# A change to a kernel

A Trainium2 kernel in Tile. Each change is traced through the code before it is run; then its result is given, and at the end why.

## The inputs

From the reference program:

~~~python
D_MODEL = 1024
BATCH = 1
SEQ = 512
DEPTH = 2
DEC_BATCH = 8
DEC_SEQ = 1
PAST_LEN = 2048
PAGE_SIZE = 128
EPS = 1e-6
D_A = D_MODEL
CONV_A_W = 3
D_SSM = 2 * D_MODEL
SSM_HEADDIM = 64
H_SSM = D_SSM // SSM_HEADDIM
G_SSM = 8
N_SSM = 128
SSM_CONV_W = 4
SSM_CONV_DIM = D_SSM + 2 * G_SSM * N_SSM
SSD_CHUNK = 128
H_ATT = 16
KV_ATT = 4
HD_ATT = 64
ROT_DIM = HD_ATT // 4
ROPE_THETA = 500000.0
WINDOW = 128
MEM_LEN = 256
X_H = 4
X_HD = D_MODEL // X_H
D_FF = 2816
FFN_CONV_W = 3
N_BRANCH = 3
IN_SIZES = (D_A, D_A, D_A, D_SSM, SSM_CONV_DIM, H_SSM, H_ATT * HD_ATT, KV_ATT * HD_ATT, KV_ATT * HD_ATT, N_BRANCH * D_MODEL)
IN_DIM = sum(IN_SIZES)
kernel_name = 'hybrid_gated_parallel_decoder_step'
~~~

## The kernel

This version passes the check below. Parts that the changes do not touch are left out, as marked.

~~~python
from contextlib import ExitStack
import numpy as np
import concourse.bass as bass
import concourse.bacc as bacc
import concourse.tile as tile
from concourse import bass_utils, mybir
F32 = mybir.dt.float32
F32R = mybir.dt.float32r
AF = mybir.ActivationFunctionType
ALU = mybir.AluOpType
AX = mybir.AxisListType
P = 128
D = 1024
SEQ = 512
NB = 8
DEPTH = 2
HALF = 260
EPS = 1e-6
DFF = 2816
NFF = DFF // P
# ... lines 21 to 26 left out
T_V, T_GB, T_GC, T_Z, T_XS, T_B, T_C, T_DT, T_Q, T_K, T_VV, T_GA, T_GBT, T_GCT = (
# ... lines 28 to 38 left out
C_ID, C_U, C_ST, C_ONE, C_MASK, C_COS, C_SIN, C_SELB, C_SELR = 0, 128, 256, 384, 512, 768, 1288, 1808, 1936
NCST = 1940
SHMASK = [i + 8 if i < 8 else (i - 8 if i < 16 else i) for i in range(32)]
def weave(*streams):
    live = [[g, n, 0] for g, n in streams]
    while live:
        s = min(live, key=lambda v: (v[2] + 0.5) / v[1])
        try:
            next(s[0])
            s[2] += 1
        except StopIteration:
            live.remove(s)
def build(tc, I, O):
# ... lines 52 to 56 left out
    with ExitStack() as es:
        cpool = es.enter_context(tc.tile_pool(name="cst", bufs=1))
# ... lines 59 to 62 left out
        dpool = es.enter_context(tc.tile_pool(name="dr", bufs=3, space=bass.MemoryType.DRAM))
        psd = es.enter_context(tc.tile_pool(name="psd", bufs=2, space=bass.MemoryType.PSUM))
        pss = es.enter_context(tc.tile_pool(name="pss", bufs=4, space=bass.MemoryType.PSUM))
        def C(s, shape=(P, 2, HALF), dt=F32):
            return ckpool.tile(list(shape), dt, tag="ck", name=nm(s))
        def S(s, shape, bufs=2, dt=F32):
            return sm.tile(list(shape), dt, tag=s, name=nm(s), bufs=bufs)
        def M(s, shape, dt=F32):
            return sm.tile(list(shape), dt, tag="m1", name=nm(s), bufs=NM1)
        def LD(s, shape):
            return ldpool.tile(list(shape), F32, tag="ld", name=nm(s))
        def PD():
            return psd.tile([P, 2, 512], F32, tag="pd", name=nm("pd"))
        def PS(shape=(P, 512)):
            return pss.tile(list(shape), F32, tag="ps", name=nm("ps"))
        V = nc.vector
        A = nc.scalar
        G = nc.gpsimd
        PE = nc.tensor
        def act(out, in_, f, **kw):
            return A.activation(out, in_, f, **kw)
        def tt(out, a, b, op):
            return V.tensor_tensor(out=out, in0=a, in1=b, op=op)
        def stt(out, a, s, b, op0, op1):
            return V.scalar_tensor_tensor(out=out, in0=a, scalar=s, in1=b, op0=op0, op1=op1)
        def AV(t, hf=None):
            return t[:, :, :HALF] if hf is None else t[:, hf, :HALF]
        def PV(t, hf=None):
            if len(t.shape) == 2:
                return t[:, 0:256]
            return t[:, :, 0:256] if hf is None else t[:, hf, 0:256]
        def SV(t, hf=None):
            if len(t.shape) == 2:
                return t[:, 256:260]
            return t[:, :, 256:260] if hf is None else t[:, hf, 256:260]
        def QV(t, hf=None, off=0):
# ... lines 99 to 101 left out
        def S8(t, hf=None):
            if hf is None:
                return t.rearrange("p (a b) -> p a b", a=2)
            return t[:, 4 * hf:4 * hf + 4]
        cst = cpool.tile([P, NCST], F32, name="cst")
        nc.sync.dma_start(out=cst, in_=I["cst"])
        ident = cst[:, C_ID:C_ID + P]
# ... lines 109 to 118 left out
        memg = cpool.tile([P, DEPTH, 8], F32, name="memg")
# ... lines 120 to 138 left out
        def dense(ap, xs):
            kt = len(xs)
            ps = PD()
            outs = [(ps[:, hf, :HALF], hf) for hf in range(2)]
            for k0 in range(0, kt, 8):
                k1 = min(kt, k0 + 8)
                mm3(load_w(ap[:, k0:k1], k1 - k0), xs[k0:k1], outs, k0 == 0, k1 == kt)
            return ps
        def window(aps, xs, evac, between=None):
            kt = len(xs)
            ws = [load_tile(ap, kt) for ap in aps]
            for hf in range(2):
                for i, w in enumerate(ws):
                    ps = PS()
                    k = 0
                    for blk in w:
                        mm3(blk, xs[k:k + blk[2]], [(ps[:, :HALF], hf)], k == 0, k + blk[2] == kt)
                        k += blk[2]
                    evac(i, ps, hf)
                    if hf == 1 and i == 0 and between is not None:
                        between()
        def split(x, s, scale=None):
            h = C(s + "h", dt=F32R)
            l = C(s + "l", dt=F32R)
            split_to(h, l, x, scale)
            return h, l
        def split_to(h, l, x, scale=None):
            if scale is None:
                A.copy(h, x)
                tt(l, x, h.bitcast(F32), ALU.subtract)
            else:
                act(h, x, AF.Copy if isinstance(scale, float) else AF.Identity, scale=scale)
                stt(l, x, scale, h.bitcast(F32), ALU.mult, ALU.subtract)
        def rms_fin(r, acc, dim, hf, scale=1.0):
            ps = PD()
            for h in ((0, 1) if hf is None else (hf,)):
                PE.matmul(ps[:, h, :HALF], ones, acc[:, h], start=True, stop=True)
            act(AV(r, hf), AV(ps, hf), AF.Ln, scale=scale / dim, bias=epst)
            act(AV(r, hf), AV(r, hf), AF.Exp, scale=-0.5)
        class Sum:
            def __init__(self):
                self.acc = None
                self.n = {}
            def add(self, x, hf=None):
                if self.acc is None:
                    self.acc = C("acc")
                for h in ((None,) if hf is None else (hf,)):
                    first = not self.n.get(h if h is not None else 0)
                    if first:
                        act(AV(self.acc, h), x, AF.Square)
                    else:
                        sq = C("sq")
                        act(AV(sq, h), x, AF.Square)
# ... lines 192 to 198 stand in the diff
                if mg[m] is None:
                    mg[m] = C("mg")
                v = ps[:, :HALF] if hf is not None else AV(ps)
                act(AV(mg[m], hf), v, AF.Identity, scale=gain(m))
                sums.add(v, hf)
# ... lines 204 to 210 stand in the diff
            sq2 = Sum()
            def finish(hf):
                rms_fin(r, sums.acc, D, hf)
# ... lines 214 to 229 stand in the diff
            for m in range(8):
                G.dma_start(out=keep[:, m], in_=mg[m])
            yield
            return mg, sp, r2
        def drain(gen):
            while True:
                try:
                    next(gen)
                except StopIteration as e:
                    return e.value
        def load_x(src, k):
            t = C("x")
            nc.sync.dma_start(out=t, in_=src[:, k])
# ... lines 243 to 263 stand in the diff
            for mb in range(2):
                for hf in range(2):
                    PE.matmul(ps[:, 256 + mb:257 + mb], sums[:, hf, mb * P:(mb + 1) * P], ones[:, 0:1],
                              start=(hf == 0), stop=(hf == 1))
# ... lines 268 to 273 stand in the diff
                    h, l, nk = load_w(I["w_xk"][L, 2 * q + i], 8)
                    ps = PD()
                    for k in range(8):
# ... lines 277 to 285 stand in the diff
                    h, l, nk = load_w(I["w_xv"][L, ch, kq].rearrange("p a (b c) -> p (a b) c", c=P), 8)
                    for i in range(2):
                        k = 2 * kq + i
                        hv = h[:, 4 * i:4 * i + 4].rearrange("p a b -> p (a b)")
                        lv = l[:, 4 * i:4 * i + 4].rearrange("p a b -> p (a b)")
                        for mb in range(2):
# ... lines 292 to 303 stand in the diff
            return mkd, mvd
# ... lines 305 to 311 stand in the diff
            nc.sync.dma_start(out=prm, in_=I["prm"][L])
            def pc(name, i=0, n=1):
                o = PO[name] + i
                return prm[:, o:o + n]
            hw = cpool.tile([P, 160], F32, tag="hw", name=f"hw{L}")
            V.tensor_scalar(hw, prm[:, PO["ssmw"]:PO["ssmw"] + 160], 0.5, None, ALU.mult)
            hf_ = cpool.tile([P, 88], F32, tag="hf", name=f"hf{L}")
            V.tensor_scalar(hf_, prm[:, PO["ffnw"]:PO["ffnw"] + 88], 0.5, None, ALU.mult)
            hg = cpool.tile([P, 16], F32, tag="hg", name=f"hg{L}")
            V.tensor_scalar(hg, pc("ssmnorm", 0, 16), 0.5, None, ALU.mult)
            an = cpool.tile([P, 1], F32, tag="an", name=f"an{L}")
            act(an[32:64], prm[32:64, PO["alog"]:PO["alog"] + 1], AF.Exp)
            def sw(k, j):
# ... lines 325 to 340 stand in the diff
            dd = C("dd", (64, 2, HALF))
            act(dd, ps[:64, :, :HALF], AF.Identity, bias=prm[:64, PO["dtb"]:PO["dtb"] + 1])
            na = C("na", (64, 2, HALF))
            stt(na, dd, -1.0, dd, ALU.mult, ALU.min)
            e = C("e", (64, 2, HALF))
            act(e, na, AF.Exp)
# ... lines 347 to 380 left out
            cstok = S("cstok", (P, 4, 32), 1)
# ... lines 382 to 384 left out
            cd = S("cd", (P, 4, 32), 1)
# ... lines 386 to 391 left out
            csd = dpool.tile([32, 512], F32, tag="csd", name=nm("csd"))
# ... lines 393 to 429 left out
            def sample_attention():
# ... lines 431 to 484 left out
            def prompt_attention():
                def scores(p, i):
# ... lines 487 to 489 left out
                    mx = S("mx", (P, 2, 2, 2))
                    sE = {}
                    for rp in range(2):
# ... lines 493 to 498 left out
                        for ei in range(2):
                            t = C("sE", (P, 2, 256))
                            sE[rp, ei] = t
                            for ri in range(2):
                                V.tensor_tensor_reduce(
                                    out=t[:, ri, :nk], in0=sT[ei][:, ri, :nk], in1=mk, scale=1.0,
                                    scalar=pc("sink", p * 8 + rp * 4 + ei * 2 + ri), op0=ALU.add, op1=ALU.max,
                                    accum_out=mx[:, rp, ei, ri:ri + 1])
                    return k0, nk, mx, sE
                def soft(p, i, st):
                    k0, nk, mx, sE = st
# ... lines 510 to 515 left out
                    sums = S("sums", (P, 2, 2, 2))
                    for rp in range(2):
                        for ei in range(2):
                            for ri in range(2):
                                act(sE[rp, ei][:, ri, :nk], sE[rp, ei][:, ri, :nk], AF.Exp,
                                    bias=nmx[:, rp, ei, ri:ri + 1], accum_out=sums[:, rp, ei, ri:ri + 1])
# ... lines 522 to 529 left out
                def transp(p, i, st):
                    k0, nk, mx, sE = st
                    PT = {}
# ... lines 533 to 544 left out
                def values(p, i, st, PT):
                    k0, nk, mx, sE = st
                    nkb = nk // P
                    op = PS((P, 4, P))
                    for kb in range(nkb):
                        blk = (k0 // P) + kb
                        for ei in range(2):
                            PE.matmul(op[ei * 64:(ei + 1) * 64].rearrange("p a b -> p (a b)"),
                                      vtok[blk // 2][:, blk % 2, p, ei * 64:(ei + 1) * 64],
                                      PT[ei, kb].rearrange("p a b -> p (a b)"), start=(kb == 0), stop=(kb == nkb - 1))
                    for rr in range(4):
# ... lines 556 to 574 stand in the diff
            gb_s = M("gb_s", (P, 8, 8))
            ya = []
            def conv_branch():
                for m in range(8):
                    ps = win(T_V + m)
                    va = C("va")
                    A.copy(va, AV(ps))
                    yield
                    ps = win(T_GC + m)
                    pb = C("pb", (P, 514))
                    G.memset(pb[:, 0:2], 0.0)
                    tt(QV(pb, None, 2), PV(va), PV(ps), ALU.mult)
                    tt(S8(sta[:, m, 2]), SV(va), SV(ps), ALU.mult)
                    c = C("cv", (P, 512))
                    act(c, pb[:, 2:514], AF.Identity, scale=pc("conva", 16 + m))
                    for k in range(2):
                        stt(c, pb[:, k:k + SEQ], pc("conva", k * 8 + m), c, ALU.mult, ALU.add)
                    G.tensor_copy(psa[:, m], pb[:, 512:514])
                    yield
                    ps = win(T_GB + m)
                    yt = C("ya")
                    tt(PV(yt), QV(c), PV(ps), ALU.mult)
# ... lines 597 to 603 stand in the diff
            cvb = M("cvb", (P, 8, 8))
            for k in range(3):
                dst = cva if k == 0 else cvb
                tt(dst, sta[:, :, k], pc("conva", 8 * k, 8).unsqueeze(2).to_broadcast([P, 8, 8]), ALU.mult)
                if k:
                    tt(cva, cva, cvb, ALU.add)
            tt(cva, cva, gb_s, ALU.mult)
            for m in range(8):
                V.tensor_copy(SV(ya[m]), S8(cva[:, m]))
            def gate(t):
                ps = win(t)
                th = C("gt")
# ... lines 616 to 624 stand in the diff
                mix.append(mt)
                if m < 7:
                    th = gate(T_GA + m + 1)
            th = gate(T_GCT)
            ocs = [split(t, "o") for t in oc]
            for m in range(8):
                ps = dense(I["w_attn_out"][L, m], ocs)
                stt(th, th, 1.0, AV(ps), ALU.add, ALU.mult)
                tt(mix[m], mix[m], th, ALU.add)
                if m < 7:
                    th = gate(T_GCT + m + 1)
# ... lines 636 to 642 stand in the diff
                G.memset(pb[:, 0:3], 0.0)
                A.copy(QV(pb, None, 3), PV(ps))
                A.copy(S8(stx[:, j, 3]), SV(ps))
                c = C("cv", (P, 512))
                act(QV(c), PV(ps), AF.Identity, scale=sw(3, 4 * g + j), bias=sb(4 * g + j))
# ... lines 648 to 654 left out
            def ssm_dense(g):
                if g < 8:
# ... lines 657 to 659 left out
                    Bc = conv_tile(T_B + g, g, 2, stx, pst)
                    yield
                    Cc = conv_tile(T_C + g, g, 3, stx, pst)
# ... lines 663 to 670 left out
                if g > 0:
                    zs = []
                    zs_s = M("zs_s", (P, 2, 8))
                    for i in range(2):
                        ps = win(T_Z + 2 * (g - 1) + i)
                        th = C("zt")
                        act(th, AV(ps), AF.Tanh, scale=0.5)
                        stt(th, th, 1.0, AV(ps), ALU.add, ALU.mult)
# ... lines 679 to 703 stand in the diff
                    tt(xd, tp[:, P:3 * P].rearrange("p (a b) -> p a b", a=4),
# ... lines 705 to 746 stand in the diff
                cvs = M("cvs", (P, 4, 8))
                cvt = M("cvt", (P, 4, 8))
                for k in range(4):
                    dst = cvs if k == 0 else cvt
                    tt(dst, stx[:, :, k], hw[:, k * 32 + 4 * g:k * 32 + 4 * g + 4].unsqueeze(2).to_broadcast([P, 4, 8]),
                       ALU.mult)
                    if k:
                        tt(cvs, cvs, cvt, ALU.add)
                tt(cvs, cvs, hw[:, 128 + 4 * g:132 + 4 * g].unsqueeze(2).to_broadcast([P, 4, 8]), ALU.add)
                act(cvt, cvs, AF.Tanh)
                stt(cvs, cvt, 1.0, cvs, ALU.add, ALU.mult)
# ... lines 758 to 764 stand in the diff
                for j in range(4):
                    PE.transpose(tp[:, j], cvs[:, j], ident)
                xst = C("xst", (8, 512))
# ... lines 768 to 770 left out
                xq = M("xq", (P, 16))
                nc.sync.dma_start(out=xq, in_=xsd.rearrange("b (r p) -> (b r) p", p=16))
                ps1 = PS((P, 256))
                PE.matmul(ps1, selb, xst[:, 256:512], start=True, stop=True)
# ... lines 775 to 781 stand in the diff
                    hs = hss[q]
                    ot = C("ot", (P, 4, P))
# ... lines 784 to 790 stand in the diff
                    yield
                ysd = dpool.tile([8, 256], F32, tag="ysd", name=nm("ysd"))
                nc.sync.dma_start(out=ysd.rearrange("b (r p) -> (b r) p", p=16), in_=yss)
                yst = M("yst", (8, 256))
                nc.sync.dma_start(out=yst, in_=ysd)
                samp[g] = (cvs, cvt, yst)
                yield
            def sample_b(g):
                cvs, cvt, yst = samp[g]
                yT = PS((P, 2, 8))
                for j in range(2):
# ... lines 802 to 808 stand in the diff
                    ysum.add(AV(yz[2 * g + j]))
                yield
            gts = []
            def gates():
# ... lines 813 to 830 stand in the diff
            mixs = [None] * 8
            def y_b(m, ps, hf):
                v = AV(ps) if hf is None else ps[:, :HALF]
                g_, x_ = AV(gts[m], hf), AV(mix[m], hf)
                stt(g_, g_, 1.0, AV(rs, hf), ALU.add, ALU.mult)
# ... lines 836 to 843 left out
            keep = dpool.tile([P, 8, 2, HALF], F32, tag="x", name=nm("xd"))
            x, xss, r2 = drain(post(I["w_out"][L], 8, mixs, lambda m: pc("mixpost", m), x_src, keep, 3,
                                    lambda m: pc("xpre", m)))
            x_src = keep
            mkd, mvd = mem_dram
            qx = [C("qx", (P, 512)) for _ in range(8)]
            qxs = M("qxs", (P, 8, 8))
            oxc = [C("ox") for _ in range(8)]
# ... lines 852 to 866 stand in the diff
                    for i in range(2):
                        qb = 2 * q2 + i
# ... lines 869 to 885 stand in the diff
                    for qb in range(4):
                        PE.transpose(tp[:, qb], sE[qb // 2][:, qb % 2, kb * P:(kb + 1) * P], ident)
                    t = C("xPT", (P, 512))
                    if kb:
                        V.tensor_copy(t, tp.rearrange("p a b -> p (a b)"))
# ... lines 891 to 917 stand in the diff
                xst = M("xstat", (NB, 4))
                V.tensor_reduce(xst[:, 0:1], ps1, AX.XY, ALU.max)
                V.tensor_scalar(xst[:, 1:2], xst[:, 0:1], -0.0625, None, ALU.mult)
                pxs = M("pxs", (NB, 2, P))
# ... lines 922 to 964 stand in the diff
                                   lambda m: pc("ffnpre", m)))
            x_src = keep
            stf = C("stf", (P, 22, 2, 8))
            G.dma_start(out=stf, in_=I["st_f"][L])
            G.dma_start(out=O["s_ffn_conv"][L, :, :, 0], in_=stf[:, :, 1])
            fnew = M("fnew", (P, 22, 8))
# ... lines 971 to 973 left out
            uss = [None] * NFF
# ... lines 975 to 1034 left out
            for j in range(8, NFF):
                uss[j] = split(us[j], "u")
            G.dma_start(out=O["p_ffn_conv"][L], in_=psf)
# ... lines 1038 to 1052 stand in the diff
    "p_ssm": (DEPTH, 8, P, 256), "p_swa_k": (DEPTH, 2, P, P), "p_swa_v": (DEPTH, 2, P, P),
    "p_ffn_conv": (DEPTH, P, NFF, 2), "p_mem_k": (DEPTH, 4, P, 2, 256), "p_mem_v": (DEPTH, 256, D),
    "s_conv_a": (DEPTH, P, 8, 2, NB), "s_ssm_conv": (DEPTH, P, 32, 3, NB), "s_ssm": (DEPTH, 8, P, 16, P),
    "s_swa_k": (DEPTH, 2, P, NB, P), "s_swa_v": (DEPTH, P, NB, 256), "s_ffn_conv": (DEPTH, P, NFF, 2, NB),
# ... lines 1057 to 1158 left out
def host_outputs(o):
    y = o["y"]
    t = y.transpose(2, 3, 1, 0).reshape(2, HALF, D)
    yp = np.ascontiguousarray(t[:, :256].reshape(1, SEQ, D))
# ... lines 1163 to 1167 left out
    p_ssm = np.ascontiguousarray(
# ... lines 1169 to 1173 left out
    s_ssm = np.ascontiguousarray(
# ... lines 1175 to 1181 left out
def kernel(**inputs):
    nc = bacc.Bacc("TRN2", target_bir_lowering=False, num_devices=1)
    host = host_inputs(inputs)
    arrays, I, O = {}, {}, {}
    for n, a in host.items():
        arrays["in_" + n] = a
        I[n] = nc.dram_tensor("in_" + n, a.shape, mybir.dt.from_np(a.dtype), kind="ExternalInput").ap()
    for n, s in _OUT_SHAPES.items():
        O[n] = nc.dram_tensor("out_" + n, s, F32, kind="ExternalOutput").ap()
# ... lines 1191 to 1194 left out
~~~

## The check

Each version is built for the chip and then run in the instruction-level simulator with its race detector on. The run must end, and the outputs must be finite and agree with the reference within bounds. A version can fail by a data race, a semaphore race, a deadlock, NaN or inf, wrong values, a read of memory that it has not written, or a refusal by the build. The simulator fills memory that was never written with NaN and refuses most reads of bytes that still belong to an earlier tile. Tile gives a tile its slot at its first write; tiles of one tag take their slots in the order in which the code first writes them, while other ready work may be reordered; a deadlock over slots is found when the kernel is built.

## Change 1, to the kernel above

~~~diff
--- before.py
+++ after.py
@@ -192,7 +192,7 @@
                         tt(AV(self.acc, h), AV(self.acc, h), AV(sq, h), ALU.add)
                 for h in ((0, 1) if hf is None else (hf,)):
                     self.n[h] = True
-        def post(w, kt, xs_, gain, src, keep, nwin, nxt=None):
+        def post(w, kt, xs_, gain, src, keep, nwin, nxt=None, between=None):
             sums = Sum()
             mg = [None] * 8
             def evac(m, ps, hf):
@@ -204,7 +204,14 @@
             for m in range(8 - nwin):
                 evac(m, dense(w[m], xs_), None)
                 yield
-            xo = [load_x(src, m) for m in range(8)]
+            if nxt:
+                xo = [load_x(src, m) for m in range(8)]
+            else:
+                xo = [[None, None] for m in range(8)]
+                for hf in range(2):
+                    for m in range(8):
+                        xo[m][hf] = M("xo", (P, HALF))
+                        nc.sync.dma_start(out=xo[m][hf], in_=src[:, m, hf])
             r = C("r")
             r2 = C("r2") if nxt else None
             sp = [(C("sph", dt=F32R), C("spl", dt=F32R)) for _ in range(8)] if nxt else None
@@ -214,16 +221,20 @@
                 for m in range(8):
                     x = AV(mg[m], hf)
                     tt(x, x, AV(r, hf), ALU.mult)
-                    tt(x, x, AV(xo[m], hf), ALU.add)
+                    tt(x, x, AV(xo[m], hf) if nxt else xo[m][hf], ALU.add)
                     if nxt:
                         split_to(AV(sp[m][0], hf), AV(sp[m][1], hf), x, nxt(m))
                 if nxt:
                     for m in range(8):
                         sq2.add(AV(mg[m], hf), hf)
                     rms_fin(r2, sq2.acc, D, hf)
+            def mid():
+                if between:
+                    between()
+                finish(0)
             if nwin:
                 window([w[m] for m in range(8 - nwin, 8)], xs_, lambda i, ps, hf: evac(8 - nwin + i, ps, hf),
-                       lambda: finish(0))
+                       mid)
                 finish(1)
             else:
                 finish(None)
@@ -243,21 +254,18 @@
             return t
         def memory_kv(L, mkd, mvd):
             sums = None
-            ms = []
+            mem = []
             for q in range(4):
-                t = C("mem", (P, 2, 256))
+                t = LD("mem", (P, 2, 256))
                 nc.sync.dma_start(out=t, in_=I["mem"][:, q])
-                sq = C("msq", (P, 2, 256))
+                sq = LD("msq", (P, 2, 256))
                 act(sq, t, AF.Square)
                 if sums is None:
                     sums = sq
                 else:
                     tt(sums, sums, sq, ALU.add)
-                h = C("mh", (P, 2, 256), F32R)
-                l = C("ml", (P, 2, 256), F32R)
-                for i in range(2):
-                    split_to(h[:, i], l[:, i], t[:, i], memg[:, L, 2 * q + i:2 * q + i + 1])
-                ms += [(h[:, 0], l[:, 0]), (h[:, 1], l[:, 1])]
+                mem.append(t)
+            yield
             ps = PS((P, 512))
             for hf in range(2):
                 PE.matmul(ps[:, 0:256], ones, sums[:, hf], start=(hf == 0), stop=(hf == 1))
@@ -268,6 +276,15 @@
             rm = S("rm", (P, 258), 1)
             act(rm, ps[:, 0:258], AF.Ln, scale=1.0 / D, bias=epst)
             act(rm, rm, AF.Exp, scale=-0.5)
+            yield
+            ms = []
+            for q in range(4):
+                h = C("mh", (P, 2, 256), F32R)
+                l = C("ml", (P, 2, 256), F32R)
+                for i in range(2):
+                    split_to(h[:, i], l[:, i], mem[q][:, i], memg[:, L, 2 * q + i:2 * q + i + 1])
+                ms += [(h[:, 0], l[:, 0]), (h[:, 1], l[:, 1])]
+            yield
             for q in range(4):
                 kt = C("km", (P, 2, 256))
                 for i in range(2):
@@ -277,9 +294,9 @@
                         for n, (a, b) in enumerate(((h, ms[k][0]), (h, ms[k][1]), (l, ms[k][0]))):
                             PE.matmul(ps[:, 0, :256], a[:, k], b, start=(k == 0 and n == 0), stop=(k == 7 and n == 2))
                     tt(kt[:, i], rm[:, 0:256], ps[:, 0, :256], ALU.mult)
+                    yield
                 G.dma_start(out=O["p_mem_k"][L, q], in_=kt)
                 G.dma_start(out=mkd[q], in_=kt)
-                yield
             for ch in range(2):
                 ps = PD()
                 for kq in range(4):
@@ -292,12 +309,12 @@
                             for n, (a, b) in enumerate(((ms[k][0], hv), (ms[k][1], hv), (ms[k][0], lv))):
                                 PE.matmul(ps[:, mb], a[:, mb * P:(mb + 1) * P], b, start=(k == 0 and n == 0),
                                           stop=(k == 7 and n == 2))
+                    yield
                 for mb in range(2):
                     t = C("vm", (P, 512))
                     act(t, ps[:, mb], AF.Copy, scale=rm[:, 256 + mb:257 + mb])
                     G.dma_start(out=O["p_mem_v"][L, mb * P:(mb + 1) * P, ch * 512:(ch + 1) * 512], in_=t)
                     G.dma_start(out=mvd[mb, ch], in_=t)
-                yield
         def mem_scratch():
             mkd = dpool.tile([4, P, 2, 256], F32, tag="mkd", name=nm("mkd"))
             mvd = dpool.tile([2, 2, P, 512], F32, tag="mvd", name=nm("mvd"))
@@ -305,7 +322,8 @@
         x_src = I["x"]
         mem_dram = mem_scratch()
         mkv = memory_kv(0, *mem_dram)
-        next(mkv)
+        for _ in range(3):
+            next(mkv)
         x = [load_x(x_src, k) for k in range(8)]
         for L in range(DEPTH):
             prm = cpool.tile([P, NPRM], F32, tag="prm", name=f"prm{L}")
@@ -325,16 +343,21 @@
                 return hw[:, k * 32 + j:k * 32 + j + 1]
             def sb(j):
                 return hw[:, 128 + j:129 + j]
-            sums = Sum()
-            for k in range(8):
-                sums.add(x[k])
-            r = C("r")
-            rms_fin(r, sums.acc, D, None)
             xin = []
-            for k in range(8):
-                stt(x[k], x[k], pc("mixpre", k), r, ALU.mult, ALU.mult)
-                xin.append(split(x[k], "xi"))
-            drain(mkv)
+            def mixer_input():
+                sums = Sum()
+                for k in range(8):
+                    sums.add(x[k])
+                    if k % 2:
+                        yield
+                r = C("r")
+                rms_fin(r, sums.acc, D, None)
+                yield
+                for k in range(8):
+                    stt(x[k], x[k], pc("mixpre", k), r, ALU.mult, ALU.mult)
+                    xin.append(split(x[k], "xi"))
+                    yield
+            weave((mkv, 17), (mixer_input(), 16))
             def win(t):
                 return dense(I["w_in"][L, t], xin)
             ps = win(T_DT)
@@ -556,19 +579,18 @@
                         A.copy(oc[p * 4 + rr][:, i // 2, (i % 2) * P:(i % 2 + 1) * P], op[:, rr])
                 units = [(p, i) for p in range(2) for i in range(4)]
                 st, pt = {}, {}
-                for n in range(len(units) + 2):
+                for n in range(len(units) + 1):
                     if n < len(units):
                         st[n] = scores(*units[n])
-                        yield
-                    if 1 <= n <= len(units):
+                    yield
+                    if n > 0:
                         pt[n - 1] = transp(*units[n - 1], st[n - 1])
-                        yield
                     if n < len(units):
                         soft(*units[n], st[n])
-                        yield
-                    if 1 <= n <= len(units):
+                    yield
+                    if n > 0:
                         values(*units[n - 1], st[n - 1], pt.pop(n - 1))
-                        yield
+                    yield
             sta = M("sta", (P, 8, 3, 8))
             G.dma_start(out=sta[:, :, 0:2], in_=I["st_a"][L])
             psa = S("psa", (P, 8, 2), 1)
@@ -597,7 +619,12 @@
                     A.copy(S8(gb_s[:, m]), SV(ps))
                     ya.append(yt)
                     yield
-            weave((conv_branch(), 24), (prompt_attention(), 36), (sample_attention(), 20))
+            att = prompt_attention()
+            satt = sample_attention()
+            for n, _ in enumerate(conv_branch()):
+                next(att)
+                if n % 3 == 1:
+                    next(satt, None)
             G.dma_start(out=O["p_conv_a"][L], in_=psa)
             G.dma_start(out=O["s_conv_a"][L], in_=sta[:, :, 1:3])
             cva = M("cva", (P, 8, 8))
@@ -616,9 +643,11 @@
                 act(th, AV(ps), AF.Tanh, scale=0.5)
                 return th
             mix = []
+            next(att, None)
             th = gate(T_GA)
             yas = [split(t, "ya") for t in ya]
             for m in range(8):
+                next(att, None)
                 ps = dense(I["w_a_out"][L, m], yas)
                 mt = C("mix")
                 stt(mt, th, 1.0, AV(ps), ALU.add, ALU.mult)
@@ -636,7 +665,7 @@
             yz = [None] * 16
             ysum = Sum()
             conv = {}
-            hstate = {}
+            zsil = {}
             def conv_tile(t, g, j, stx, pst):
                 ps = win(t)
                 pb = C("pb", (P, 515))
@@ -679,25 +708,33 @@
                         A.copy(S8(zs_s[:, i]), SV(th))
                         zs.append(th)
                         yield
-                    for i in range(2):
-                        y = yz[2 * (g - 1) + i]
-                        tt(PV(y), PV(y), PV(zs[i]), ALU.mult)
-                    hstate[g - 1] = zs_s
+                    zsil[g - 1] = (zs, zs_s)
             def ssd(g):
                 stx, Bc, Cc, xs = conv[g]
                 ys = [C("yz") for i in range(2)]
                 yz[2 * g], yz[2 * g + 1] = ys
-                hprev = None
                 hs4 = slice(4 * g, 4 * g + 4)
-                for c in range(4):
+                E, csb, tok, hst = {}, {}, {}, {}
+                def load(c):
+                    csb[c] = C("csb", (P, 4, P))
+                    nc.sync.dma_start(out=csb[c], in_=bass.AP(
+                        tensor=csd.tensor, offset=csd.offset + 4 * g * 512 + c * P, ap=[[0, P], [512, 4], [1, P]]))
+                def decay(c):
+                    E[c] = C("E", (P, 4, P))
+                    for h in range(4):
+                        act(E[c][:, h], csb[c][:, h], AF.Relu, scale=-1.0,
+                            bias=cstok[:, c, 4 * g + h:4 * g + h + 1])
+                    act(E[c], E[c], AF.Exp, scale=-1.0)
+                    if c > 0:
+                        act(csb[c], csb[c], AF.Exp)
+                def turn(c):
                     cs_ = slice(c * P, (c + 1) * P)
-                    csb = C("csb", (P, 4, P))
-                    G.dma_start(out=csb, in_=bass.AP(tensor=csd.tensor, offset=csd.offset + 4 * g * 512 + c * P,
-                                                     ap=[[0, P], [512, 4], [1, P]]))
                     tp = PS()
                     PE.transpose(tp[:, 0:P], Bc[:, cs_], ident)
                     PE.transpose(tp[:, P:2 * P], xs[0][:, cs_], ident)
                     PE.transpose(tp[:, 2 * P:3 * P], xs[1][:, cs_], ident)
+                    cb = PS((P, P))
+                    PE.matmul(cb, Bc[:, cs_], Cc[:, cs_], start=True, stop=True)
                     Bt = M("Bt", (P, P))
                     A.copy(Bt, tp[:, 0:P])
                     xd = M("xd", (P, 4, 64))
@@ -705,42 +742,49 @@
                        dtok[:, c, hs4].unsqueeze(2).to_broadcast([P, 4, 64]), ALU.mult)
                     xdd = M("xdd", (P, 4, 64))
                     tt(xdd, xd, dec[:, c, hs4].unsqueeze(2).to_broadcast([P, 4, 64]), ALU.mult)
-                    cb = PS((P, P))
-                    PE.matmul(cb, Bc[:, cs_], Cc[:, cs_], start=True, stop=True)
                     cbm = M("cbm", (P, P))
                     tt(cbm, cb, Um, ALU.mult)
-                    E = C("E", (P, 4, P))
-                    for h in range(4):
-                        act(E[:, h], csb[:, h], AF.Relu, scale=-1.0, bias=cstok[:, c, 4 * g + h:4 * g + h + 1])
-                    act(E, E, AF.Exp, scale=-1.0)
-                    tt(E, E, cbm.unsqueeze(1).to_broadcast([P, 4, P]), ALU.mult)
+                    tt(E[c], E[c], cbm.unsqueeze(1).to_broadcast([P, 4, P]), ALU.mult)
                     if c > 0:
-                        act(csb, csb, AF.Exp)
-                        tt(csb, csb, Cc[:, cs_].unsqueeze(1).to_broadcast([P, 4, P]), ALU.mult)
-                    yield
+                        tt(csb[c], csb[c], Cc[:, cs_].unsqueeze(1).to_broadcast([P, 4, P]), ALU.mult)
+                    tok[c] = (Bt, xd, xdd)
+                def outp(c):
+                    cs_ = slice(c * P, (c + 1) * P)
+                    Bt, xd, xdd = tok[c]
                     stp = PS((P, 256))
                     PE.matmul(stp, Bt, xdd.rearrange("p a b -> p (a b)"), start=True, stop=True)
                     yp = PS((P, 2, P))
                     for i in range(2):
                         for q in range(2):
-                            PE.matmul(yp[q * 64:(q + 1) * 64, i], xd[:, 2 * i + q], E[:, 2 * i + q],
+                            PE.matmul(yp[q * 64:(q + 1) * 64, i], xd[:, 2 * i + q], E[c][:, 2 * i + q],
                                       start=True, stop=(c == 0))
                         if c > 0:
                             for q in range(2):
-                                PE.matmul(yp[q * 64:(q + 1) * 64, i], hprev[:, 2 * i + q],
-                                          csb[:, 2 * i + q], start=False, stop=True)
+                                PE.matmul(yp[q * 64:(q + 1) * 64, i], hst[c - 1][:, 2 * i + q],
+                                          csb[c][:, 2 * i + q], start=False, stop=True)
                     hn = M("hst", (P, 4, 64))
                     if c == 0:
                         V.tensor_copy(hn.rearrange("p a b -> p (a b)"), stp)
                     else:
-                        tt(hn, hprev, cd[:, c, hs4].unsqueeze(2).to_broadcast([P, 4, 64]), ALU.mult)
+                        tt(hn, hst[c - 1], cd[:, c, hs4].unsqueeze(2).to_broadcast([P, 4, 64]), ALU.mult)
                         tt(hn, hn, stp.rearrange("p (a b) -> p a b", a=4), ALU.add)
-                    hprev = hn
+                    hst[c] = hn
                     for i in range(2):
                         stt(ys[i][:, c // 2, (c % 2) * P:(c % 2 + 1) * P], xs[i][:, cs_], pc("dvec", 2 * g + i),
                             yp[:, i], ALU.mult, ALU.add)
-                    yield
-                G.dma_start(out=O["p_ssm"][L, g], in_=hprev.rearrange("p a b -> p (a b)"))
+                for n in range(6):
+                    if n == 0:
+                        load(0)
+                    if n < 3:
+                        load(n + 1)
+                    if n < 4:
+                        decay(n)
+                    if n >= 2:
+                        outp(n - 2)
+                    if 1 <= n < 5:
+                        turn(n - 1)
+                    yield
+                G.dma_start(out=O["p_ssm"][L, g], in_=hst[3].rearrange("p a b -> p (a b)"))
             samp = {}
             def sample_a(g):
                 stx = conv[g][0]
@@ -758,7 +802,7 @@
                 hss = []
                 for q in range(4):
                     hs = LD("hs", (P, 4, P))
-                    G.dma_start(out=hs, in_=I["ssm"][L, g, :, 4 * q:4 * q + 4])
+                    nc.sync.dma_start(out=hs, in_=I["ssm"][L, g, :, 4 * q:4 * q + 4])
                     hss.append(hs)
                 yield
                 tp = PS((8, 4, P))
@@ -775,7 +819,6 @@
                 BC = M("BC", (P, 2, P))
                 A.copy(BC.rearrange("p a b -> p (a b)"), ps1)
                 yield
-                yield
                 V.tensor_scalar(xq, xq, dsm[:, g:g + 1], None, ALU.mult)
                 yss = M("yss", (P, 16))
                 for q in range(4):
@@ -784,7 +827,7 @@
                     for i in range(4):
                         act(ot[:, i], BC[:, 0], AF.Copy, scale=xq[:, 4 * q + i:4 * q + i + 1])
                     stt(hs, hs, dsm[:, 8 + g:9 + g], ot, ALU.mult, ALU.add)
-                    nc.sync.dma_start(out=O["s_ssm"][L, g, :, 4 * q:4 * q + 4], in_=hs)
+                    G.dma_start(out=O["s_ssm"][L, g, :, 4 * q:4 * q + 4], in_=hs)
                     tt(ot, hs, BC[:, 1:2].to_broadcast([P, 4, P]), ALU.mult)
                     for i in range(4):
                         act(ot[:, i], ot[:, i], AF.Copy, accum_out=yss[:, 4 * q + i:4 * q + i + 1])
@@ -802,7 +845,10 @@
                     PE.transpose(yT[:, j], yst[:, j * P:(j + 1) * P], ident[:8, :8])
                 for j in range(2):
                     stt(cvt[:, j], cvs[:, j], pc("dvec", 2 * g + j), yT[:, j], ALU.mult, ALU.add)
-                tt(cvt[:, 0:2], cvt[:, 0:2], hstate[g], ALU.mult)
+                zs, zs_s = zsil[g]
+                tt(cvt[:, 0:2], cvt[:, 0:2], zs_s, ALU.mult)
+                for j in range(2):
+                    tt(PV(yz[2 * g + j]), PV(yz[2 * g + j]), PV(zs[j]), ALU.mult)
                 for j in range(2):
                     V.tensor_copy(SV(yz[2 * g + j]), S8(cvt[:, j]))
                 for j in range(2):
@@ -813,18 +859,31 @@
                 for m in range(8):
                     gts.append(gate(T_GBT + m))
                     yield
-            for g in range(10):
-                streams = []
-                if g < 9:
-                    streams.append((ssm_dense(g), 6 if 0 < g < 8 else (4 if g == 0 else 2)))
+            sa_prev = None
+            for g in range(9):
+                tiles = ssm_dense(g)
+                sd = ssd(g - 1) if g else iter(())
+                sa = sample_a(g - 1) if g else iter(())
+                n = 0
+                for n, _ in enumerate(tiles):
+                    next(sd, None)
+                    if n == 0 and sa_prev:
+                        drain(sa_prev)
+                    if n == 2 and g >= 2:
+                        next(sample_b(g - 2))
+                    if n in (0, 1, 3, 4, 5):
+                        next(sa, None)
                 if g == 8:
-                    streams.append((gates(), 8))
-                if 1 <= g <= 8:
-                    streams.append((ssd(g - 1), 8))
-                    streams.append((sample_a(g - 1), 9))
-                if g >= 2:
-                    streams.append((sample_b(g - 2), 1))
-                weave(*streams)
+                    for n, _ in enumerate(gates()):
+                        next(sd, None)
+                        if n != 0:
+                            next(sa, None)
+                        if n == 6:
+                            drain(sa)
+                else:
+                    drain(sd)
+                sa_prev = sa
+            drain(sample_b(7))
             yzs = [split(yz[j], "yz", hg[:, j:j + 1]) for j in range(16)]
             rs = C("rs")
             rms_fin(rs, ysum.acc, 2048, None, 0.25)
@@ -852,15 +911,16 @@
             def xq_evac(m, ps, hf):
                 tt(QV(qx[m], hf), PV(r2, hf), PV(ps, hf), ALU.mult)
                 tt(S8(qxs[:, m], hf), SV(r2, hf), SV(ps, hf), ALU.mult)
-            def xq_dense():
-                window([I["w_xq"][L, m] for m in range(3)], xss, xq_evac)
-                yield
-                for m in range(3, 8):
-                    xq_evac(m, dense(I["w_xq"][L, m], xss), None)
-                    yield
-            def cross_prompt(h, kt_, vt_):
-                mx = S("xmx", (P, 4))
-                sums = S("xsum", (P, 4))
+            st = {}
+            def load_mem(h):
+                kt_ = C("km", (P, 2, 256))
+                nc.sync.dma_start(out=kt_, in_=mkd[h])
+                vt_ = C("vm", (P, 2, 256))
+                for kb in range(2):
+                    nc.sync.dma_start(out=vt_[:, kb], in_=mvd[kb, h // 2, :, (h % 2) * 256:(h % 2) * 256 + 256])
+                st["mem", h] = (kt_, vt_)
+            def p_scores(h):
+                kt_, vt_ = st["mem", h]
                 sE = []
                 for q2 in range(2):
                     ps = PS((P, 2, 256))
@@ -869,17 +929,21 @@
                         for kd in range(2):
                             PE.matmul(ps[:, i], qx[2 * h + kd][:, qb * P:(qb + 1) * P], kt_[:, kd],
                                       start=(kd == 0), stop=(kd == 1))
-                    V.tensor_reduce(mx[:, 2 * q2:2 * q2 + 2], ps, AX.X, ALU.max)
-                    V.tensor_scalar(mx[:, 2 * q2:2 * q2 + 2], mx[:, 2 * q2:2 * q2 + 2], -0.0625, None, ALU.mult)
+                    mx = S("xmx", (P, 2), 4)
+                    sums = S("xsum", (P, 2), 4)
+                    V.tensor_reduce(mx, ps, AX.X, ALU.max)
+                    V.tensor_scalar(mx, mx, -0.0625, None, ALU.mult)
                     t = C("xE", (P, 2, 256))
                     for i in range(2):
-                        act(t[:, i], ps[:, i], AF.Exp, scale=0.0625, bias=mx[:, 2 * q2 + i:2 * q2 + i + 1],
-                            accum_out=sums[:, 2 * q2 + i:2 * q2 + i + 1])
-                    V.reciprocal(sums[:, 2 * q2:2 * q2 + 2], sums[:, 2 * q2:2 * q2 + 2])
+                        act(t[:, i], ps[:, i], AF.Exp, scale=0.0625, bias=mx[:, i:i + 1],
+                            accum_out=sums[:, i:i + 1])
+                    V.reciprocal(sums, sums)
                     for i in range(2):
-                        V.tensor_scalar(t[:, i], t[:, i], sums[:, 2 * q2 + i:2 * q2 + i + 1], None, ALU.mult)
+                        V.tensor_scalar(t[:, i], t[:, i], sums[:, i:i + 1], None, ALU.mult)
                     sE.append(t)
-                    yield
+                st["sE", h] = sE
+            def p_turn(h):
+                sE = st["sE", h]
                 PT = []
                 for kb in range(2):
                     tp = PS((P, 4, P))
@@ -891,27 +955,41 @@
                     else:
                         A.copy(t, tp.rearrange("p a b -> p (a b)"))
                     PT.append(t)
-                yield
+                st["PT", h] = PT
+            def p_out(h):
+                kt_, vt_ = st["mem", h]
+                PT = st["PT", h]
                 for db in range(2):
                     ps = PS()
                     for kb in range(2):
-                        PE.matmul(ps, vt_[kb][:, db * P:(db + 1) * P], PT[kb], start=(kb == 0), stop=(kb == 1))
+                        PE.matmul(ps, vt_[:, kb, db * P:(db + 1) * P], PT[kb], start=(kb == 0), stop=(kb == 1))
                     A.copy(PV(oxc[2 * h + db]), QV(ps))
-                yield
-            def cross_sample(h):
-                kt_, vt_ = [], []
-                ps1 = PS((P, 2, NB))
-                for b in range(NB):
-                    t = LD("xk", (P, 2, 256))
-                    G.dma_start(out=t, in_=I["mem_k"][L, b, :, 2 * h:2 * h + 2])
+            def s_load(name, h, part):
+                lst = []
+                for b in range(4 * part, 4 * part + 4):
+                    t = (LD if name == "mem_k" else C)(name, (P, 2, 256))
+                    if name == "mem_k":
+                        nc.sync.dma_start(out=t, in_=I[name][L, b, :, 2 * h:2 * h + 2])
+                    else:
+                        nc.sync.dma_start(out=t, in_=I[name][L, b, h])
+                    lst.append(t)
+                st[name, h, part] = lst
+            def s_scores(h, part):
+                if part == 0:
+                    st["sc", h] = PS((P, 2, NB))
+                ps1 = st["sc", h]
+                for b in range(4 * part, 4 * part + 4):
+                    t = st["mem_k", h, part][b % 4]
                     for kb in range(2):
                         for i in range(2):
                             PE.matmul(ps1[:, kb, b:b + 1], t[:, i, kb * P:(kb + 1) * P],
                                       qxs[:, 2 * h + i, b:b + 1], start=(i == 0), stop=(i == 1))
-                    if b % 4 == 3:
-                        yield
-                sxs = M("sxs", (P, 2, NB))
-                V.tensor_copy(sxs, ps1)
+                if part:
+                    sxs = M("sxs", (P, 2, NB))
+                    V.tensor_copy(sxs, ps1)
+                    st["sxs", h] = sxs
+            def s_soft(h):
+                sxs = st["sxs", h]
                 ps1 = PS((NB, 2, P))
                 for kb in range(2):
                     PE.transpose(ps1[:, kb], sxs[:, kb], ident)
@@ -922,43 +1000,59 @@
                 act(pxs, ps1, AF.Exp, scale=0.0625, bias=xst[:, 1:2], accum_out=xst[:, 2:3])
                 V.reciprocal(xst[:, 3:4], xst[:, 2:3])
                 V.tensor_scalar(pxs, pxs, xst[:, 3:4], None, ALU.mult)
-                yield
+                st["pxs", h] = pxs
+            def s_turn(h):
                 ps1 = PS((P, 2, NB))
                 for kb in range(2):
-                    PE.transpose(ps1[:, kb], pxs[:, kb], ident[:NB, :NB])
-                V.tensor_copy(sxs, ps1)
-                oxp = PS((P, 2, NB))
-                for b in range(NB):
-                    t = LD("xv", (P, 2, 256))
-                    G.dma_start(out=t, in_=I["mem_v"][L, b, h])
+                    PE.transpose(ps1[:, kb], st["pxs", h][:, kb], ident[:NB, :NB])
+                V.tensor_copy(st["sxs", h], ps1)
+            def s_out(h, part):
+                if part == 0:
+                    st["so", h] = PS((P, 2, NB))
+                oxp = st["so", h]
+                sxs = st["sxs", h]
+                for b in range(4 * part, 4 * part + 4):
+                    t = st["mem_v", h, part][b % 4]
                     for db in range(2):
                         for kb in range(2):
                             PE.matmul(oxp[:, db, b:b + 1], t[:, kb, db * P:(db + 1) * P], sxs[:, kb, b:b + 1],
                                       start=(kb == 0), stop=(kb == 1))
-                    if b % 4 == 3:
-                        yield
-                for db in range(2):
-                    V.tensor_copy(SV(oxc[2 * h + db]), S8(oxp[:, db]))
-            def cross():
-                for h in range(4):
-                    kt_ = C("km", (P, 2, 256))
-                    nc.sync.dma_start(out=kt_, in_=mkd[h])
-                    vt_ = []
-                    for kb in range(2):
-                        t = C("vm", (P, 256))
-                        nc.sync.dma_start(out=t, in_=mvd[kb, h // 2, :, (h % 2) * 256:(h % 2) * 256 + 256])
-                        vt_.append(t)
-                    gens = [cross_prompt(h, kt_, vt_), cross_sample(h)]
-                    for _ in range(5):
-                        for gen in gens:
-                            next(gen, None)
-                        yield
-                    for gen in gens:
-                        for _ in gen:
-                            pass
-            xq = xq_dense()
-            next(xq)
-            weave((xq, 8), (cross(), 21))
+                if part:
+                    for db in range(2):
+                        V.tensor_copy(SV(oxc[2 * h + db]), S8(oxp[:, db]))
+            def head(h):
+                s_load("mem_k", h, 1)
+                s_scores(h, 0)
+                p_scores(h)
+                yield
+                s_scores(h, 1)
+                p_turn(h)
+                s_load("mem_v", h, 0)
+                yield
+                s_soft(h)
+                p_out(h)
+                s_load("mem_v", h, 1)
+                yield
+                s_turn(h)
+                s_out(h, 0)
+                yield
+                s_out(h, 1)
+                yield
+            load_mem(0)
+            s_load("mem_k", 0, 0)
+            window([I["w_xq"][L, m] for m in range(3)], xss, xq_evac)
+            live = []
+            for n in range(11):
+                if n % 2 == 0 and n // 2 < 4:
+                    live.append(head(n // 2))
+                for gen in list(live):
+                    if next(gen, "end") == "end":
+                        live.remove(gen)
+                if n % 2 == 1 and n // 2 + 1 < 4:
+                    load_mem(n // 2 + 1)
+                    s_load("mem_k", n // 2 + 1, 0)
+                if n < 5:
+                    xq_evac(n + 3, dense(I["w_xq"][L, n + 3], xss), None)
             oxsp = [split(t, "oxs") for t in oxc]
             keep = dpool.tile([P, 8, 2, HALF], F32, tag="x", name=nm("xd"))
             x, xss, r = drain(post(I["w_xo"][L], 8, oxsp, lambda m: pc("xpost", m), x_src, keep, 3,
@@ -1038,15 +1132,17 @@
             G.dma_start(out=O["s_ffn_conv"][L, :, :, 1], in_=fnew)
             last = L == DEPTH - 1
             keep = O["y"] if last else dpool.tile([P, 8, 2, HALF], F32, tag="x", name=nm("xd"))
-            fin = post(I["w_ffn_out"][L], NFF, uss, lambda m: pc("ffnpost", m), x_src, keep, 1)
-            for _ in range(7):
-                next(fin)
+            fin = post(I["w_ffn_out"][L], NFF, uss, lambda m: pc("ffnpost", m), x_src, keep, 1,
+                       between=None if last else lambda: next(mkv))
             if not last:
                 mem_dram = mem_scratch()
                 mkv = memory_kv(L + 1, *mem_dram)
-            x, _, _ = drain(fin)
+                next(mkv)
+            for _ in range(5):
+                next(fin)
             if not last:
                 next(mkv)
+            x, _, _ = drain(fin)
             x_src = keep
 _OUT_SHAPES = {
     "y": (P, 8, 2, HALF), "p_conv_a": (DEPTH, P, 8, 2), "p_ssm_conv": (DEPTH, P, 32, 3),
~~~

### Trace

**Step 1. The hunks, in order.**
- `post`: gains `between`. Without `nxt`, `xo` becomes 16 `M("xo", (P, HALF))` tiles (tag m1); with `nxt` it is unchanged. `mid` calls `between` and then `finish(0)`.
- `memory_kv`: `mem` and `msq` move from tag ck to tag ld. The body is cut into phases by yields. Three `next` calls come before layer 0.
- Mixer input becomes a generator woven with `mkv`.
- `prompt_attention`: three yields per trip, nine trips. The attention `weave` is replaced by counted `next` calls, with a tail in the `T_GA` loop.
- SSM: `hstate` becomes `zsil`. The multiply by `zs` moves to `sample_b`. `ssd` is pipelined over six trips (csb, E in ck; Bt, xd, xdd, hst in m1).
- `sample_a`: DMA queues swapped, one yield removed. The loop over g becomes counted `next` calls.
- Cross attention: split into staged functions, with `mem_v` in ck, `mem_k` in ld, and an 11-trip driver.
- The FFN end reorders `fin` and `mkv`.

**Step 2. `post`.** Is the new operand the right shape? `xo[m][hf]` is (128, 260) and so is `AV(mg[m], hf)`. Its load reads `src[:, m, hf]` of a [P, 8, 2, HALF] source. The only caller without `nxt` has nwin 1, so `finish` gets hf 0 and then 1, never None. An m1 tile of 1040 bytes against the earlier 1024 is small growth. If hf 1 loads wait for slots, `finish(0)` frees the first eight, and it writes no new m1 tile.

**Step 3. `memory_kv` phases.** Layer 0: three `next` calls do loads and squares, then `rm`, then `ms`. Layer 1: one before the five `next(fin)`, one after, and the third through `between`, in the window at hf 1, i 0. Both enter the weave with `ms` built. What remains is 8 yields for km and 8 for vm. The ld tag must hold four `mem`, `sums` and one transient `msq`, six in all. The pool's bufs are in a left-out line, so no verdict rests on it. The vm `PD` is held across yields, and `rms_fin` needs one more, which fits bufs=2.

**Step 4. Mixer weave.** `weave` runs each generator to its end whatever the weights, so `xin` has 8 pairs before `win(T_DT)`. `prm` is loaded earlier.

**Step 5. Prompt attention.** It has 9 × 3 = 27 yields, and `conv_branch` has 8 × 3 = 24, so the bare `next(att)` never meets the end. Yield 25 is the empty first phase of trip 8. Then m = 0 runs `transp` for unit 7 and m = 1 runs `values`. `ocs` is split only after that loop, so the prompt part of `oc` is complete.

**Step 6. Sample attention.** `n % 3 == 1` holds for n = 1, 4, ..., 22, eight calls, and nothing drains `satt` later. The removed line gave it weight 20. If its body has more than seven yields, whatever follows its eighth is lost. The body is left out, so this stays an open risk.

**Step 7. `ssd`.** n = 0: load 0 and 1, decay 0. n = 1: load 2, decay 1, turn 0. n = 2: load 3, decay 2, `outp(0)`, turn 1. n = 5: `outp(3)`. Every `outp(c)` finds `tok[c]` from one trip before, and `hst[c - 1]` exists. `csb[c]` is exponentiated only after E has read it. The matmuls with `start=False` follow a `start=True` on the same 64 partitions and columns. The second q block starts on other quadrants, so it does not clear the first block's bits. Reads before writes do not occur here.

**Step 8. The loop over g, first and middle trips.** How often does `tiles` yield? The removed line counts 4 for g = 0, 6 for 0 < g < 8 and 2 for g = 8. The printed body agrees on the z part: `for i in range(2)` with one yield each, then `zsil[g - 1] = (zs, zs_s)` without a yield.
g = 0: sd and sa are empty.
g = 2: n = 0 drains `sample_a(0)`, so `samp[0]` exists. n = 2 runs `next(sample_b(0))`. `zsil[0]` came from `ssm_dense(1)`, exhausted at g = 1. The four `ssd(0)` outputs were complete by the end of g = 1. `sample_b` does all its work before its single yield, so one `next` is enough.
g = 7: n = 2 runs `sample_b(5)`.

**Step 9. Last trip, g = 8.** Does `sample_b(6)` run? `ssm_dense(8)` skips the `if g < 8:` block and yields in the two z trips, so n takes 0 and 1 only. The line `if n == 2 and g >= 2:` is never true. The branch `if g == 8:` then enumerates `gates()`, and inside it only `next(sd, None)`, `next(sa, None)` and `drain(sa)` appear. Its own n == 2 does not reach the `sample_b` line, which is in the other loop. After the loop comes `drain(sample_b(7))`, with 7 fixed. The calls are therefore 0, 1, 2, 3, 4, 5 and 7. Sample 6 is skipped. Left-out lines 663-670 sit after `Cc = conv_tile(...)` inside the g < 8 block; the removed weight 2 for g = 8 speaks against a third yield.

**Step 10. What the missing call wrote.** For g = 6, `sample_b` has `V.tensor_copy(SV(yz[2 * g + j]), S8(cvt[:, j]))`, the writer of columns 256:260 of both halves of `yz[12]` and `yz[13]`. Is there another writer? `ssd(6)` writes only `ys[i][:, c // 2, (c % 2) * P:(c % 2 + 1) * P]`, columns 0 to 255. The z multiply touches `PV`, also 0:256, and is skipped too. So those columns have no writer under this tile.

**Step 11. The reader.** `yzs = [split(yz[j], "yz", hg[:, j:j + 1]) for j in range(16)]` passes the whole (128, 2, 260) tile. `split_to` runs `act(h, x, AF.Identity, scale=scale)` over all 260 columns. For j = 12 it reads eight floats per partition that were never written in that tile, in a ck slot that earlier tiles have used. The missing `ysum.add` for these tiles and the missing z factor would also make values wrong, but only afterwards.

**Step 12. Cross attention.** Head h starts at n = 2h. Head 1 needs qx 2 and 3, and 3 is evacuated at n = 0. Head 3 starts at 6 and needs 6 and 7, evacuated at n = 3 and 4. `load_mem(h)` runs at n = 2h - 1. Head 3's fifth phase is n = 10, the last trip. PSUM tiles held across phases are `sc` of one head and `so` of the one before, two of four slots. Nothing is missing here.

**Step 13. Weighing.** The skipped `sample_b(6)` is certain on every schedule and meets its reader in layer 0. The `satt` count could give a fault of the same kind earlier. A slot deadlock in ld or m1 is only possible, since the sizes are unseen. The forecast is a refused read of unwritten bytes of `yz[12]` at the split, ahead of any comparison of values.

Verdict before the run: it reads memory that it has not written, or goes out of bounds (chance of passing: 5 in 100).

### Result

The version read memory that it had not written, or went out of bounds.

~~~text
RuntimeError: Attempt to read data for sbuf tensor yz_1440_9976 (id: 1123) accessed memory that's potentially conflicting with
  - zt_1317_9211 (line 67, 
~~~

## Trying a fix

Step 9 found it: the last trip never calls `sample_b(6)`. The cut message's `yz_1440_9976` (id 1123) is then likely `yz[12]`, read by `split`; `zt_1317_9211` is the tile whose bytes its unwritten columns still are. The `gates()` loop skips `sa` at n = 0, the fitting place.

~~~diff
--- before.py
+++ after.py
@@ -877,5 +877,7 @@
                     for n, _ in enumerate(gates()):
                         next(sd, None)
-                        if n != 0:
+                        if n == 0:
+                            next(sample_b(6))
+                        else:
                             next(sa, None)
                         if n == 6:
~~~

By then `sample_a(6)` is drained, `ssd(6)` finished and `zsil[6]` set, so columns 256:260, the z factor and the `ysum` terms of `yz[12]` and `yz[13]` exist before the splits. Like earlier trips, the call follows three `sd` and two `sa` calls. Slot pressure in ck and m1 changes slightly. The `satt` count remains open, though the split of `oc` comes earlier in the code and drew no refusal. A later fault could still show. Chance of passing: 86 in 100.

The patched version passed the check.

The patched version passes, so the missing call was the fault. The patch cures it and adds no more order than the earlier trips have. It gives up nothing of the change: `else` keeps `next(sa, None)` on the same trips. A call just before `drain(sample_b(7))` would be another place to mend, not tried. The run leaves the left-out `sample_attention` uncounted, and the patched version was not run on a chip.

## Why change 1 failed

The rule comes from the check: the simulator refuses most reads of bytes that a tile has not written, whatever an earlier tile left there. Before the change `streams.append((sample_b(g - 2), 1))` stood under `if g >= 2:` in a loop to g = 9, and `weave` ran each stream to its end, so every index was reached whatever the yield counts.

A chip would be harmed too (not run). By the code, stale values enter the sample columns, the z product is missing for two tiles, and `ysum` covers 14 of 16 tiles, which spoils the normalisation of every token.

The trace in hindsight. Step 9 decided the case and holds: it listed the calls made on the last trip. Steps 10 and 11 hold as well and led to the reader. Step 9 leaned on the removed weight 2 for the left-out part, and the passing run bears out its index. Steps 3, 6 and 13 left open the slots of ld and m1 and the yields of `sample_attention`. The patched version keeps the `n % 3 == 1` calls, the ld loads and the m1 `xo` tiles unchanged, so under this check none of the three is a fault.

To carry over. When a weave that ran each generator to its end is replaced by counted `next` calls, list the indices called over all trips, the last one with its shorter generator included, and compare them with the full range of tiles that the reader takes.
